# A change to a kernel

A Trainium2 kernel in Tile. Each change is traced through the code before it is run; then its result is given, and at the end why.

## The inputs

From the reference program:

~~~python
D_MODEL = 1024
BATCH = 1
SEQ = 1024
DEPTH = 1
GDN_HEADS = 8
GDN_HEAD_DIM = 128
GDN_WIDTH = GDN_HEADS * GDN_HEAD_DIM
CONV_K = 5
GLA_HEADS = 4
GLA_KEY_DIM = D_MODEL // 2
GLA_VAL_DIM = D_MODEL
GLA_HEAD_K = GLA_KEY_DIM // GLA_HEADS
GLA_HEAD_V = GLA_VAL_DIM // GLA_HEADS
GLA_GATE_RANK = 16
GLA_GATE_NORMALIZER = 16.0
CHUNK = 64
NORM_EPS = 1e-6
IN_SIZES = [
    3 * GDN_WIDTH,
    GDN_WIDTH,
    GDN_HEADS,
    GDN_HEADS,
    GDN_HEADS,
    GDN_HEADS,
    GLA_KEY_DIM,
    GLA_KEY_DIM,
    GLA_VAL_DIM,
    GLA_VAL_DIM,
    GLA_GATE_RANK,
    GLA_GATE_RANK,
    D_MODEL,
    D_MODEL,
]
N_IN = int(sum(IN_SIZES))
IN_SPLITS = [int(s) for s in np.cumsum(IN_SIZES)[:-1]]
kernel_name = "bidir_gdn_gla_gated_hybrid"
_drawn_inputs = setup_inputs
def setup_inputs(seed: int = 0) -> dict:
    key = jax.random.key(seed)
    ks = jax.random.split(key, 20)
    L, D = DEPTH, D_MODEL
    def nrm(k, shape, scale):
        return jax.random.normal(k, shape, jnp.float32) * scale
    def dt_bias(k):
        u = jax.random.uniform(k, (L, GDN_HEADS), jnp.float32)
        dt = jnp.exp(u * (math.log(0.1) - math.log(0.001)) + math.log(0.001))
        return dt + jnp.log(-jnp.expm1(-dt))
    def a_log(k):
        return jnp.log(jax.random.uniform(k, (L, GDN_HEADS), jnp.float32, 1.0, 16.0))
    return {
        "x": nrm(ks[0], (BATCH, SEQ, D), 1.0),
        "ln_pre_w": 1.0 + nrm(ks[1], (L, D), 0.02),
        "w_in": nrm(ks[2], (L, D, N_IN), D ** -0.5),
        "conv_w": nrm(ks[3], (L, CONV_K, 3 * GDN_WIDTH), CONV_K ** -0.5),
        "a_log_fwd": a_log(ks[4]),
        "a_log_bwd": a_log(ks[5]),
        "dt_bias_fwd": dt_bias(ks[6]),
        "dt_bias_bwd": dt_bias(ks[7]),
        "gdn_norm_w": 1.0 + nrm(ks[8], (L, GDN_HEAD_DIM), 0.02),
        "w_proj_gdn": nrm(ks[9], (L, GDN_WIDTH, D), GDN_WIDTH ** -0.5),
        "gk_w2_fwd": nrm(ks[10], (L, GLA_GATE_RANK, GLA_KEY_DIM), GLA_GATE_RANK ** -0.5),
        "gk_b2_fwd": nrm(ks[11], (L, GLA_KEY_DIM), 0.01),
        "gk_w2_bwd": nrm(ks[12], (L, GLA_GATE_RANK, GLA_KEY_DIM), GLA_GATE_RANK ** -0.5),
        "gk_b2_bwd": nrm(ks[13], (L, GLA_KEY_DIM), 0.01),
        "gla_norm_w": 1.0 + nrm(ks[14], (L, GLA_HEAD_V), 0.02),
        "w_proj_gla": nrm(ks[15], (L, GLA_VAL_DIM, D), GLA_VAL_DIM ** -0.5),
        "w_out": nrm(ks[16], (L, D, D), D ** -0.5),
        "ln_post_w": 1.0 + nrm(ks[17], (L, D), 0.02),
    }
def setup_inputs(seed=0):
    import zlib
    import numpy as np
    out = dict(_drawn_inputs(seed))
    spreads = {}
    factors = {'gdn_norm_w': 21.851,
     'gk_b2_fwd': 25.664,
     'gk_b2_bwd': 26.59,
     'gla_norm_w': 23.866,
     'ln_post_w': 12.016}
    for name, (base, spread) in spreads.items():
        noise = np.random.default_rng([zlib.crc32(name.encode()), seed]).standard_normal(out[name].shape)
        drawn = base * np.exp(spread * noise) if base else spread * noise
        out[name] = __import__('jax').numpy.asarray(drawn.astype(out[name].dtype))
    for name, factor in factors.items():
        out[name] = (out[name] * factor).astype(out[name].dtype)
    return out
~~~

## The kernel

This version passes the check below. Parts that the changes do not touch are left out, as marked.

~~~python
from contextlib import ExitStack, contextmanager
import concourse.bass as bass
import concourse.tile as tile
from concourse import mybir
from concourse._compat import with_exitstack
from concourse.act_sets import SETS
F32 = mybir.dt.float32
F32R = mybir.dt.float32r
AF = mybir.ActivationFunctionType
ALU = mybir.AluOpType
P = 128
T = 1024
D = 1024
NT = T // P
KD = D // P
KH = KD // 2
HA = 8
HB = 4
EPS = 1e-6
C_Z = 3072
C_AB = 4096
C_QB = 4128
C_KB = 4640
C_VB = 5152
C_GB = 6176
C_R = 7200
C_GA = 7232
C_GBT = 8256
WRAW, WSPLIT, XS, XP = 2, 4, 4, 3
A_ORDER = (1, 0, 2)
X_POOL = (1, 3, 5, 7)
LO_POOL = "azqv"
GA_AHEAD, GA_HEAD = 2, 2
GDN_FILL = [0, 0, 0, 0, 0, 0, 0, 13]
GLA_FILL = [1, 1, 1]
EXP_LN = [t.name for t in SETS].index("natural_log_exp_and_others")
SILU = [t.name for t in SETS].index("silu_and_others")
SQRT = [t.name for t in SETS].index("sqrt_and_others")
P_HEAD = 100000
P_Z = 115000
P_Y = 10000
P_DT = 12000
P_FILL = 10000000
CONSTS = {}
def const_array():
# ... lines 46 to 52 left out
    parts["il"] = f(k >= i)
    parts["su"] = f(k > i)
    parts["sl"] = f(k < i)
    cf = np.where(i >= 64, f((k >= 64) & (k <= i)), -f((k > i) & (k <= 63)))
# ... lines 57 to 66 left out
    for n, a in parts.items():
        CONSTS[n] = (off, a.shape[1])
        off += a.shape[1]
    return np.ascontiguousarray(np.concatenate(list(parts.values()), 1), dtype=np.float32)
@with_exitstack
def layer_kernel(
# ... lines 73 to 75 left out
    gdn_norm_w, w_proj_gdn, gk_w2_fwd, gk_b2_fwd, gk_w2_bwd, gk_b2_bwd,
    gla_norm_w, w_proj_gla, w_out, ln_post_w, consts, out,
):
    nc = tc.nc
# ... lines 80 to 82 left out
    PS = bass.MemoryType.PSUM
    const = ctx.enter_context(tc.tile_pool(name="const", bufs=1))
    small = ctx.enter_context(tc.tile_pool(name="small", bufs=2))
    wpool = ctx.enter_context(tc.tile_pool(name="wpool", bufs=2))
    gpool = ctx.enter_context(tc.tile_pool(name="gpool", bufs=2))
    hpool = ctx.enter_context(tc.tile_pool(name="hpool", bufs=1))
    dram = ctx.enter_context(tc.tile_pool(name="dram", bufs=1, space=bass.MemoryType.DRAM))
    pj = ctx.enter_context(tc.tile_pool(name="pj", bufs=2, space=PS))
    pg = ctx.enter_context(tc.tile_pool(name="pg", bufs=2, space=PS))
    psc = ctx.enter_context(tc.tile_pool(name="psc", bufs=1, space=PS))
    pacc = ctx.enter_context(tc.tile_pool(name="pacc", bufs=1, space=PS))
    @contextmanager
    def at(priority):
        before = tc.cur_priority
        tc.cur_priority = priority
        yield
        tc.cur_priority = before
    def bank(pool, tag, name):
        return pool.tile([P, 512], F32, tag=tag, name=name)
    def pool_mul(o, a, b):
        nc.vector.tensor_tensor(o, a, b, op=ALU.mult)
    def pool_add(o, a, b):
        nc.vector.tensor_tensor(o, a, b, op=ALU.add)
    def half(t):
        return slice(t * 512, t * 512 + 512)
    def by128(t):
        return t.rearrange("p (n i) -> p n i", i=P)
    def mm3(ps, lh, ll, rh, rl, n):
        steps = [(a, b, k) for k in range(n) for a, b in ((lh, rh), (lh, rl), (ll, rh))]
        for s, (a, b, k) in enumerate(steps):
            nc.tensor.matmul(ps, lhsT=a(k), rhs=b(k), start=(s == 0), stop=(s == len(steps) - 1))
    gdn_w = const.tile([P, 1], F32, name="gdn_w")
    gla_w = const.tile([P, 2], F32, name="gla_w")
    eps_t = {}
    for n, e in (("e6", EPS), ("eq", EPS * EPS * P), ("one", 1.0)):
        eps_t[n] = const.tile([P, 1], F32, name=f"eps_{n}")
        nc.gpsimd.memset(eps_t[n], e)
    hh = [hpool.tile([P, KD, 512], F32R, name=f"hh{i}") for i in range(2)]
    hl = [hpool.tile([P, KD, 512], F32R, name=f"hl{i}") for i in range(2)]
    oa_d, ob_d = (dram.tile([P, KD, T], F32, name=f"o{n}_d") for n in "ab")
    eg_d = dram.tile([2, HA, T], F32, name="eg_d")
    cr_d = dram.tile([HA, 2, T], F32, name="cr_d")
    z_d = dram.tile([P, HA, T], F32, name="z_d")
    r_d = dram.tile([32, T], F32, name="r_d")
    r3_d = dram.tile([2, 3, 17, T], F32, name="r3_d")
    w3_d = dram.tile([2, 3, 17, HB, 2, P], F32, name="w3_d")
    gt_d = [dram.tile([P, KD, T], F32, name=f"gt_d{i}") for i in range(2)]
    def split(src, hi, lo):
        nc.scalar.copy(hi, src)
        nc.vector.tensor_tensor(lo, src, hi.bitcast(F32), op=ALU.subtract)
    def load_w(src, cols, name, g):
        n = sum(w for _, w, _ in cols)
        kn = 512 // n
        raw = wpool.tile([P, kn, n], F32, tag="wraw", name=f"raw_{name}_{g}", bufs=WRAW)
# ... lines 137 to 139 left out
        hi = wpool.tile([P, kn, n], F32R, tag="whi", name=f"hi_{name}_{g}", bufs=WSPLIT)
        lo = wpool.tile([P, kn, n], F32R, tag="wlo", name=f"lo_{name}_{g}", bufs=WSPLIT)
# ... lines 142 to 153 left out
    def plan_gates(place, n):
        gate_at[place] = [left.pop(0) for _ in range(min(n, len(left)))]
        plan.extend(gate_of(i) for i in gate_at[place])
# ... lines 157 to 175 left out
    def load_ahead():
        while len(loaded) < min(used[0] + WSPLIT, len(halves)):
            n_, src_, cols_, g_ = halves[len(loaded)]
            loaded.append(load_w(src_, cols_, n_, g_))
    def next_w(name, g):
        u = used[0]
        assert halves[u][0] == name and halves[u][3] == g, (halves[u], name)
        load_ahead()
        used[0] += 1
        return loaded[u]
    def project_tokens(name, th, evac):
# ... lines 187 to 198 left out
        for b in range(2):
            evac(b, ps[b])
    def piece(ps, hi, lo, src, th, g, kn, cols=slice(0, 512)):
        for k in range(kn):
            kk = g * kn + k
            for a, b in ((hi, src[0]), (hi, src[1]), (lo, src[0])):
                nc.tensor.matmul(ps[:, cols], lhsT=a[:, k, :], rhs=b[th][:, kk, cols],
                                 start=kk == 0 and a is hi and b is src[0],
                                 stop=kk == KD - 1 and a is lo)
    def project(name, evac, src=None):
        ps = [bank(pj, "pj", f"pj_{name}_{th}") for th in range(2)]
        for g in range(2):
            hi, lo = next_w(name, g)
            for th in range(2):
                piece(ps[th], hi, lo, src or (hh, hl), th, g, KH)
        for th in range(2):
            evac(th, ps[th])
    def in_steps(name, ps, gn):
        w = [next_w(name, g) for g in range(gn)]
        def step(th, cols):
            for g in range(gn):
                piece(ps[th], *w[g], (hh, hl), th, g, KD // gn, cols)
        return [lambda th=th, c=c: step(th, slice(c, c + 256)) for th in range(2) for c in (0, 256)]
    def project_out(name, dst):
        def evac(th, ps):
            for c in range(2):
                g_ = gpool.tile([P, 256], F32, tag="gt", name=f"g{name}_{th}_{c}")
                nc.scalar.copy(g_, ps[:, 256 * c:256 * c + 256])
                nc.sync.dma_start(dst[:, half(th)][:, 256 * c:256 * c + 256], g_)
        project(name, evac)
    def gates(place):
        for i in gate_at[place]:
            project_out(f"t{i}", gt_d[i // KD][:, i % KD])
    mconst_cm = tc.tile_pool(name="mconst", bufs=1)
    mconst = mconst_cm.__enter__()
    o_y, _ = CONSTS["yinit"]
    o_c, _ = CONSTS["cf"]
    call = mconst.tile([P, CONSTS["su"][0]], F32, name="call")
    cw = mconst.tile([P, 24, 5], F32, name="cw")
    def cst(n):
        o, w = CONSTS[n]
        return call[:, o:o + w]
    ident = cst("ident")
    mask = (cst("iu"), cst("il"))
    oi, _ = CONSTS["iu"]
    mask2 = call[:, oi:oi + 256].rearrange("p (d i) -> p d i", d=2)
    def table(n):
        tc.keep_in_program_order(nc.scalar.add_instruction(mybir.InstLoadActFuncSet(
            name=nc.get_next_instruction_name(), engine=mybir.EngineType.Activation, ins=[], outs=[],
            act_func_set_id=n)))
    def exp_ln_table():
        table(EXP_LN)
    table(SQRT)
    with tc.tile_pool(name="xpool", bufs=2) as xpool:
        xt = [xpool.tile([P, D], F32, tag="xt", name=f"xt{t}", bufs=NT) for t in range(NT)]
        wpre = xpool.tile([P, D], F32, tag="wpre", name="wpre", bufs=1)
        cwn = xpool.tile([5, 3 * D], F32, name="cwn", tag="cwn", bufs=1)
        for t in range(4):
            nc.sync.dma_start(xt[t], x[t * P:(t + 1) * P, :])
            if t == 0:
                nc.sync.dma_start(wpre, ln_pre_w.broadcast_to([P, D]))
                nc.sync.dma_start(call, consts[:, :CONSTS["su"][0]])
        r_x = {}
        def stats(t):
            sq = xpool.tile([P, D], F32, tag="xq", name=f"sq{t}")
            ss, r = (xpool.tile([P, 1], F32, tag=n, name=f"{n}{t}", bufs=NT) for n in ("ssx", "rx"))
            i = nc.scalar.activation(sq, xt[t], AF.Square, accum_out=ss)
            if t < 4:
                tc.keep_in_program_order(i)
            tc.keep_in_program_order(nc.scalar.activation(r, ss, AF.Sqrt, bias=eps_t["e6"][:, 0:1], scale=1.0 / D))
            nc.vector.reciprocal(r, r)
            r_x[t] = r
        pts = {}
        def scaled(t):
            xs = xpool.tile([P, D], F32, tag="xs", name=f"xs{t}", bufs=XS)
            if t in X_POOL:
                nc.gpsimd.tensor_tensor(xs, xt[t], wpre, op=ALU.mult)
                nc.vector.tensor_scalar(xs, xs, r_x[t], None, op0=ALU.mult)
            else:
                nc.vector.scalar_tensor_tensor(xs, xt[t], r_x[t], wpre, op0=ALU.mult, op1=ALU.mult)
            pts[t] = [bank(*((psc, f"s{g}") if t % 2 else (pg, "g")), f"pt{t}_{g}") for g in range(2)]
            for g in range(2):
                for j in range(4):
                    k = 4 * g + j
                    nc.tensor.transpose(pts[t][g][:, j * P:(j + 1) * P], xs[:, k * P:(k + 1) * P], ident)
        def halves_of(t):
            for g in range(2):
                sl = (slice(None), slice(4 * g, 4 * g + 4), slice((t % 4) * P, (t % 4 + 1) * P))
                split(by128(pts[t][g]), hh[t // 4][sl], hl[t // 4][sl])
        for t in range(4):
            stats(t)
# ... lines 290 to 306 left out
        ps_sm = [pacc.tile([64, 512], F32, tag=f"o{th}", name=f"pj_sm_{th}") for th in range(2)]
        ps_a = [bank(pj, "pj", f"pj_first_{th}") for th in range(2)]
        sm_steps = in_steps("sm", ps_sm, 1)
# ... lines 310 to 318 left out
    SC = [P, 2, HA, NT]
    be = mconst.tile(SC, F32, name="be")
    nb = mconst.tile(SC, F32, name="nb")
    ev = mconst.tile([P, 2, 3, HA, NT], F32, name="ev")
    nE = mconst.tile(SC, F32, name="nE")
    def scan_gates(pool):
        ta_, tb_, tc_ = (pool.tile([P, 512], F32, tag="t2", name=f"scr{i}", bufs=4) for i in range(3))
        part = lambda t, o, n: t[:, o * P:(o + n) * P]
        v4 = lambda t: t.rearrange("p (d h n) -> p d h n", h=HA, n=NT)
        alog = tc_[:, 0:2 * HA].rearrange("p (d h) -> p d h", h=HA)
        dtb = tc_[:, 2 * HA:4 * HA].rearrange("p (d h) -> p d h", h=HA)
        for d, (al, dt) in enumerate(((a_log_fwd, dt_bias_fwd), (a_log_bwd, dt_bias_bwd))):
            nc.scalar.dma_start(alog[:, d, :], al.broadcast_to([P, HA]))
            nc.scalar.dma_start(dtb[:, d, :], dt.broadcast_to([P, HA]))
        smT = pool.tile([64, T], F32, tag="osq", name="smT", bufs=1)
        stl = pool.tile([P, 2, P], F32, tag="stl", name="stl", bufs=1)
        nc.scalar.dma_start(stl, consts[:, CONSTS["su"][0]:CONSTS["su"][0] + 2 * P].rearrange("p (d i) -> p d i", d=2))
        mid = pool.tile([P, 2, 130], F32, tag="t2", name="mid", bufs=4)
        nc.scalar.dma_start(mid, consts[:, o_c:o_c + 260].rearrange("p (d i) -> p d i", d=2))
        strict = [stl[:, d] for d in range(2)]
        ones = part(tb_, 3, 1)
        nc.gpsimd.memset(ones, 1.0)
        for th in range(2):
            nc.vector.tensor_copy(smT[:, half(th)], ps_sm[th])
        nc.sync.dma_start(r_d, smT[0:32])
        pab = bank(pg, "g", "pab")
# ... lines 345 to 350 left out
        av = v4(part(tb_, 0, 1))
        nc.vector.tensor_tensor(av, ab[:, 0:2], dtb.unsqueeze(3).broadcast_to(SC), op=ALU.add)
        sp = v4(part(tb_, 1, 1))
        lb = v4(part(tc_, 1, 1))
        for o, v in ((sp, av), (lb, ab[:, 2:4])):
            nc.scalar.activation(o, v, AF.Abs)
            nc.scalar.activation(o, o, AF.Exp, scale=-1.0)
            nc.scalar.activation(o, o, AF.Ln, bias=eps_t["one"][:, 0:1])
        nc.vector.scalar_tensor_tensor(fl(sp), fl(av), 0.0, fl(sp), op0=ALU.max, op1=ALU.add)
        nc.vector.scalar_tensor_tensor(fl(lb), fl(ab[:, 2:4]), 0.0, fl(lb), op0=ALU.min, op1=ALU.subtract)
        nc.scalar.activation(be, lb, AF.Exp)
        nc.scalar.activation(alog, alog, AF.Exp)
        lg = v4(part(tb_, 2, 1))
        nc.vector.tensor_tensor(lg, sp, alog.unsqueeze(3).broadcast_to(SC), op=ALU.mult)
        nc.vector.tensor_scalar(lg, lg, -1.0, None, op0=ALU.mult)
        psg = bank(pg, "g", "psg")
        for d in range(2):
            rhs = lg[:, d].rearrange("p h n -> p (h n)")
            for q, m in enumerate((mask[d], strict[d], ones)):
                o = (d * 3 + q) * 64
                nc.tensor.matmul(psg[:, o:o + 64], lhsT=m, rhs=rhs, start=True, stop=True)
            o = 384 + d * 64
            nc.tensor.matmul(psg[:, o:o + 64], lhsT=mid[:, d, :P], rhs=rhs, start=True, stop=True)
        nc.scalar.activation(ev, psg[:, :384].rearrange("p (d q h n) -> p d q h n", d=2, q=3, h=HA), AF.Exp)
        nc.vector.tensor_scalar(nE, ev[:, :, 0], -1.0, None, op0=ALU.mult)
        cm = part(ta_, 0, 1)
        nc.vector.tensor_scalar(cm, psg[:, 384:512], 16.0, None, op0=ALU.mult)
        nc.vector.tensor_tensor(fl(nb), fl(lb), cm, op=ALU.subtract)
        peg = bank(pg, "g", "peg")
        for d in range(2):
            nc.tensor.transpose(peg[:64, d * P:(d + 1) * P], ev[:, d, 0].rearrange("p h n -> p (h n)"), ident)
            nc.tensor.transpose(peg[:64, (2 + d) * P:(3 + d) * P], cm[:, d * 64:d * 64 + 64], ident)
        eg = pool.tile([64, 4, P], F32, tag="t2", name="eg", bufs=4)
# ... lines 384 to 388 left out
    def finish(o_ps, wcol, rs, zs, o, dst, kc):
        pool_mul(zs, rs, zs)
        for sl, ps in o_ps:
            nc.vector.scalar_tensor_tensor(o[:, sl], ps, wcol, zs[:, sl], op0=ALU.mult, op1=ALU.mult)
        nc.sync.dma_start(dst[:, kc], o)
    def rs_of(sq, pair, lhsT, eps, name, banks):
        for i, b in enumerate(banks):
            pm = bank(*b, f"pm_{name}_{i}")
            if pair is None:
                nc.tensor.matmul(pm, lhsT=lhsT, rhs=sq[:, half(i)], start=True, stop=True)
            else:
                split(sq[:, half(i)], *pair)
                nc.tensor.matmul(pm, lhsT=lhsT, rhs=pair[0], start=True, stop=False)
                nc.tensor.matmul(pm, lhsT=lhsT, rhs=pair[1], start=False, stop=True)
            nc.scalar.activation(sq[:, half(i)], pm, AF.Ln, bias=eps_t[eps][:, 0:1])
        return nc.scalar.activation(sq, sq, AF.Exp, scale=-0.5)
    U = 2 * NT
    FW, BW = slice(0, NT), slice(NT, U)
    B32 = lambda b: slice(32 * b, 32 * b + 32)
    H64 = (slice(0, 64), slice(64, 128))
    def gdn_project(h, pool):
        a = [pool.tile([P, T], F32, tag=f"a{j}", name=f"{'qkv'[j]}{h}", bufs=2) for j in range(3)]
        silu = lambda t: tc.keep_in_program_order(nc.scalar.activation(t, t, AF.Silu))
        for j in A_ORDER:
            xp = pool.tile([P, T + 4], F32, tag="xp", name=f"xp{j}_{h}", bufs=XP)
            nc.gpsimd.memset(xp[:, 0:2], 0.0)
            nc.gpsimd.memset(xp[:, T + 2:T + 4], 0.0)
            evac = lambda th, ps: nc.scalar.copy(xp[:, 2 + th * 512:2 + th * 512 + 512], ps)
            if h == 0 and j == A_ORDER[0]:
                evac(0, ps_a[0])
                for i in range(2, 4):
                    a_steps[i]()
                evac(1, ps_a[1])
            else:
                project(f"a{j}_{h}", evac)
            ct = j * 8 + h
            if j == 0:
                nc.scalar.mul(a[j], xp[:, 0:T], cw[:, ct, 0:1])
            else:
                nc.vector.tensor_scalar(a[j], xp[:, 0:T], cw[:, ct, 0:1], None, op0=ALU.mult)
            for k in range(1, 5):
                nc.vector.scalar_tensor_tensor(a[j], xp[:, k:k + T], cw[:, ct, k:k + 1], a[j], op0=ALU.mult, op1=ALU.add)
            if h == 0 and j == A_ORDER[0]:
                table(SILU)
                silu(a[j])
                exp_ln_table()
        if h == 0:
            table(SILU)
            for j in A_ORDER[1:]:
                silu(a[j])
            exp_ln_table()
            with at(P_FILL):
                project_out("z0", z_d[:, 0])
            return a
        project_out(f"z{h}", z_d[:, h])
        zs[h - 1] = gdn_z(h - 1, pool)
        table(SILU)
        for t in a + [zs[h - 1]]:
            silu(t)
        exp_ln_table()
        return a
    zs = {}
    def gla_stacks(pool):
        t2 = lambda n, dt=F32: pool.tile([64, 512], dt, tag="t2", name=n, bufs=4)
        w2 = t2("w2")
        nc.gpsimd.memset(w2, 0.0)
        zero = t2("zero")
        nc.gpsimd.memset(zero, 0.0)
        for d, (w, b) in enumerate(((gk_w2_fwd, gk_b2_fwd), (gk_w2_bwd, gk_b2_bwd))):
            nc.sync.dma_start(w2[32 * d:32 * d + 16, :], w[0])
            nc.sync.dma_start(w2[32 * d + 16:32 * d + 17, :], b)
        wh, wl = t2("w2h", F32R), t2("w2l", F32R)
        split(w2, wh, wl)
        heads = lambda t: t.rearrange("r (h c) -> r h c", h=HB)
        for d in range(2):
            rows = slice(32 * d, 32 * d + 17)
            for i, w in enumerate((wh, wh, wl)):
                nc.sync.dma_start(w3_d[d, i, :, :, d], heads(w[rows].bitcast(F32)))
                nc.sync.dma_start(w3_d[d, i, :, :, 1 - d], heads(zero[0:17]))
        for th in range(2):
            r = t2(f"r{th}")
            nc.gpsimd.memset(r, 1.0)
            for d in range(2):
                nc.sync.dma_start(r[32 * d:32 * d + 16], r_d[16 * d:16 * d + 16, half(th)])
            rh, rl = t2(f"r{th}h", F32R), t2(f"r{th}l", F32R)
            split(r, rh, rl)
            for d in range(2):
                for i, a in enumerate((rh, rl, rh)):
                    nc.sync.dma_start(r3_d[d, i, :, half(th)], a[32 * d:32 * d + 17].bitcast(F32))
    def gdn_z(h, pool):
        z = pool.tile([P, T], F32, tag="zs", name=f"zs{h}", bufs=1)
        nc.sync.dma_start(z, z_d[:, h])
        return z
    def gdn_decay(h, pool):
        dt = pool.tile([P, U, P], F32, tag="dt", name=f"dt{h}", bufs=2)
        nc.sync.dma_start(dt.rearrange("p u i -> p (u i)"),
                          cr_d[h:h + 1].rearrange("h d t -> h (d t)").broadcast_to([P, 2 * T]))
        for d in range(2):
            s = 1 - 2 * d
            us = slice(d * NT, (d + 1) * NT)
            nc.gpsimd.affine_select(dt[:, us], dt[:, us], pattern=[[0, NT], [s, P]], compare_op=ALU.is_ge,
                                    fill=-1e30, base=0, channel_multiplier=-s)
        return dt
    def gdn_inverse(h, pool, sm, qkv, dt):
        qT, kT, vT = qkv
        t2 = lambda n, shape: pool.tile(shape, F32, tag="t2", name=f"{n}{h}", bufs=4)
        ktok = pool.tile([P, T], F32, tag="ktok", name=f"ktok{h}", bufs=2)
        vtok = vT
        n2 = sm.tile([P, NT], F32, tag="n2", name=f"n2_{h}")
        for g in range(2):
            pk = bank(pg, "g", f"pk{h}_{g}")
            for j in range(4):
                n = 4 * g + j
                nc.tensor.transpose(pk[:, j * P:(j + 1) * P], kT[:, n * P:(n + 1) * P], ident)
            nc.scalar.copy(ktok[:, half(g)], pk)
            for j in range(4):
                n = 4 * g + j
                sq = pk[:, j * P:(j + 1) * P]
                nc.scalar.activation(sq, sq, AF.Square, accum_out=n2[:, n:n + 1])
        rk2 = sm.tile([P, NT], F32, tag="rk2", name=f"rk2_{h}")
        nk = sm.tile([P, NT], F32, tag="nk", name=f"nk_{h}")
        nc.vector.tensor_scalar(n2, n2, EPS, None, op0=ALU.add)
        nc.vector.reciprocal(rk2, n2)
        c1 = sm.tile([P, 2, NT], F32, tag="c1", name=f"c1_{h}")
        c2 = sm.tile([P, 2, NT], F32, tag="c2", name=f"c2_{h}")
        tc.keep_in_program_order(nc.scalar.activation(nk, n2, AF.Ln))
        bias = sm.tile([P, 2, NT], F32, tag="bias", name=f"bias_{h}")
        nc.vector.tensor_tensor(bias, nb[:, :, h], nk.unsqueeze(1).broadcast_to([P, 2, NT]), op=ALU.subtract)
        nc.vector.tensor_tensor(c1, be[:, :, h], rk2.unsqueeze(1).broadcast_to([P, 2, NT]), op=ALU.mult)
        nc.vector.tensor_tensor(c2, c1, ev[:, :, 1, h], op=ALU.mult)
        for g in range(2):
            for d in range(2):
                for n in range(4 * g, 4 * g + 4):
                    u = d * NT + n
                    nc.scalar.activation(dt[:, u], dt[:, u], AF.Exp, bias=bias[:, d, n:n + 1])
        um = pool.tile([P, U, P], F32, tag="um", name=f"um{h}", bufs=2)
        for g in range(2):
            pk = bank(pg, "g", f"pgr{h}_{g}")
            for j in range(4):
                ns = slice((4 * g + j) * P, (4 * g + j + 1) * P)
                nc.tensor.matmul(pk[:, j * P:(j + 1) * P], lhsT=kT[:, ns], rhs=kT[:, ns], start=True, stop=True)
            for d in range(2):
                us = slice(d * NT + 4 * g, d * NT + 4 * g + 4)
                nc.vector.tensor_tensor(um[:, us], by128(pk), dt[:, us], op=ALU.mult)
        ul = t2("ul", [P, 32, U])
        uc = t2("uc", [P, NT, 32])
        for b in range(4):
            nc.scalar.copy(ul[B32(b), :, FW], um[B32(b), FW, B32(b)].rearrange("p u i -> p i u"))
            nc.vector.transpose(uc[B32(b)], um[B32(b), BW, B32(b)])
        nc.vector.tensor_copy(ul[:, :, BW], uc.rearrange("p u i -> p i u"))
        ul2 = pool.tile([P, 32, 32], F32, tag="ul2", name=f"ulb{h}", bufs=1)
        nc.vector.transpose(ul2, ul.unsqueeze(2).broadcast_to([P, 32, 2, U]))
        yl = t2("yl", [P, 32, 16])
        nc.gpsimd.dma_start(yl.rearrange("p r s -> p (r s)"), consts[:, o_y:o_y + 512])
        for i in range(31, 0, -1):
            for par in range(2):
# ... lines 545 to 548 left out
                tmp = sm.tile([P, 31 * 8], F32, tag=f"tmp{par}", name=f"tmp{h}_{i}_{par}", bufs=1)
                tv = tmp[:, :i * w_].rearrange("p (r s) -> p r s", s=w_)
                yv = yl.rearrange("p r (s e) -> p e r s", e=2)[:, par, :, s0:]
                nc.vector.tensor_tensor(tv, ul2[:, i, 0:i].unsqueeze(2).broadcast_to([P, i, w_]),
                                        yv[:, i].unsqueeze(1).broadcast_to([P, i, w_]), op=ALU.mult)
                nc.vector.tensor_tensor(yv[:, 0:i], yv[:, 0:i], tv, op=ALU.subtract)
        yt = t2("yt", [P, 16, 32])
        nc.vector.tensor_copy(yt, yl.rearrange("p r s -> p s r"))
        yt2 = t2("ytb", [P, 16, 2, 16])
        nc.vector.transpose(yt2.rearrange("p s h u -> p (s h u)"), yt.rearrange("p s r -> p (s r)"))
        yq = t2("yq", [P, U, 32])
        nc.vector.tensor_copy(yq.rearrange("p u (s h) -> p s h u", h=2), yt2)
        xq = t2("xq", [P, U, 32])
        nc.vector.transpose(xq.rearrange("p u i -> p (u i)"), yq.rearrange("p u i -> p (u i)"))
        ysrc = lambda d: yq if d == 0 else xq
        xsrc = lambda d: xq if d == 0 else yq
        us_of = (FW, BW)
        for d in range(2):
            for b in range(4):
                nc.scalar.copy(um[B32(b), us_of[d], B32(b)], ysrc(d)[B32(b), us_of[d], :])
        xa = t2("xa", [P, NT, 64])
        nc.gpsimd.memset(xa, 0.0)
        nc.vector.tensor_copy(xa[B32(0), :, 0:32], xq[B32(0), FW, :])
# ... lines 572 to 576 left out
        for d in range(2):
            for a, e in pairs[d]:
                for n in range(NT):
                    u = d * NT + n
                    nc.tensor.matmul(p1[B32(e), n * 32:n * 32 + 32], lhsT=um[B32(a), u, B32(e)],
                                     rhs=xsrc(d)[B32(a), u, :], start=True, stop=True)
        p1s = t2("p1s", [P, NT, 32])
        nc.vector.tensor_scalar(p1s.rearrange("p n i -> p (n i)"), p1[:, :256], -1.0, None, op0=ALU.mult)
        py = bank(pg, "g", f"py_{h}")
        for d in range(2):
            for a, e in pairs[d]:
                for n in range(NT):
                    u = d * NT + n
                    nc.tensor.matmul(py[B32(a), n * 32:n * 32 + 32], lhsT=p1s[B32(e), n, :],
                                     rhs=um[B32(e), u, B32(e)], start=True, stop=True)
        px = bank(pg, "g", f"px_{h}")
        for d, e in ((0, 1), (1, 2)):
            for n in range(NT):
                u = d * NT + n
                nc.tensor.matmul(px[B32(e), n * 32:n * 32 + 32], lhsT=um[B32(e), u, B32(e)],
                                 rhs=p1s[B32(e), n, :], start=True, stop=True)
        v32 = lambda ps: ps[:, :256].rearrange("p (n i) -> p n i", i=32)
        for d in range(2):
            for a, e in pairs[d]:
                (nc.vector.tensor_copy, nc.scalar.copy)[d](um[B32(a), us_of[d], B32(e)], v32(py)[B32(a)])
        nc.vector.tensor_copy(xa[B32(1), :, 0:32], v32(px)[B32(1)])
        nc.vector.tensor_copy(xa[B32(2), :, 32:64], v32(px)[B32(2)])
        p2 = bank(pg, "g", f"p2_{h}")
        for d in range(2):
            a, e = H64[d], H64[1 - d]
            for n in range(NT):
                nc.tensor.matmul(p2[e, n * 64:n * 64 + 64], lhsT=um[a, d * NT + n, e], rhs=xa[a, n, :],
                                 start=True, stop=True)
        p2s = t2("p2s", [P, NT, 64])
        nc.scalar.mul(p2s.rearrange("p n i -> p (n i)"), p2, -1.0)
        p3 = bank(pg, "g", f"p3_{h}")
        for d in range(2):
            a, e = H64[d], H64[1 - d]
            for n in range(NT):
                nc.tensor.matmul(p3[a, n * 64:n * 64 + 64], lhsT=p2s[e, n, :], rhs=um[e, d * NT + n, e],
                                 start=True, stop=True)
        for d in range(2):
            a, e = H64[d], H64[1 - d]
            (nc.vector.tensor_copy, nc.scalar.copy)[d](um[a, us_of[d], e], p3[a].rearrange("p (n i) -> p n i", i=64))
        tc.keep_in_program_order(nc.scalar.activation(nk, nk, AF.Exp, scale=0.5))
        for g in range(2):
            pv = bank(pg, "g", f"pv{h}_{g}")
            for j in range(4):
                n = 4 * g + j
                nc.tensor.transpose(pv[:, j * P:(j + 1) * P], vT[:, n * P:(n + 1) * P], ident)
            nc.vector.tensor_tensor(by128(vtok[:, half(g)]), by128(pv),
                                    nk[:, 4 * g:4 * g + 4].unsqueeze(2).broadcast_to([P, 4, P]), op=ALU.mult)
        for g in range(2):
            pk = bank(pg, "g", f"pkq{h}_{g}")
            for j in range(4):
                ns = slice((4 * g + j) * P, (4 * g + j + 1) * P)
                nc.tensor.matmul(pk[:, j * P:(j + 1) * P], lhsT=kT[:, ns], rhs=qT[:, ns], start=True, stop=True)
            for d in range(2):
                us = slice(d * NT + 4 * g, d * NT + 4 * g + 4)
                nc.vector.tensor_tensor(dt[:, us], by128(pk), dt[:, us], op=ALU.mult)
        return dt, um, ktok, vtok, c2
    def gdn_scan(h, pool, sm, qkv, dt, um, ktok, vtok, c2):
        qT, kT, _ = qkv
        qes = []
        for d in range(2):
            qe = pool.tile([P, T], F32, tag="qe", name=f"qe{d}_{h}", bufs=2)
            nc.sync.dma_start(qe, eg_d[d, h:h + 1, :].broadcast_to([P, T]))
            nc.vector.tensor_tensor(qe, qe, qT, op=ALU.mult)
            qes.append(qe)
        osq = pool.tile([P, T], F32, tag="osq", name=f"osq{h}", bufs=1)
        nc.scalar.activation(osq, qT, AF.Square, scale=P * EPS ** 0.5)
        po = [bank(pacc, f"o{g}", f"po{h}_{g}") for g in range(2)]
        po_n = lambda n: po[n // 4][:, (n % 4) * P:(n % 4 + 1) * P]
        S = [None, None]
# ... lines 651 to 655 left out
        def add_o(n, lhsT, rhs):
            b = n // 4
            count[b] += 1
            nc.tensor.matmul(po_n(n), lhsT=lhsT, rhs=rhs, start=count[b] == 1, stop=count[b] == len(todo[b]))
        for s in range(NT):
            un = [(0, s), (1, NT - 1 - s)]
            pc = [bank(psc, f"s{d}", f"psc{h}_{d}_{s}") for d in range(2)]
            r, vn, vd = [None] * 2, [None] * 2, [None] * 2
            for d, n in un:
                ns = slice(n * P, (n + 1) * P)
                if s == 0:
                    r[d] = vtok[:, ns]
                else:
                    nc.tensor.matmul(pc[d][:, 0:P], lhsT=kT[:, ns], rhs=S[d], start=True, stop=True)
                    r[d] = sm.tile([P, P], F32, tag=f"r{d}", name=f"r{h}_{d}_{s}", bufs=1)
                    nc.vector.scalar_tensor_tensor(r[d], pc[d][:, 0:P], nE[:, d, h, n:n + 1], vtok[:, ns],
                                                   op0=ALU.mult, op1=ALU.add)
            for d, n in un:
                nc.tensor.matmul(pc[d][:, P:2 * P], lhsT=um[:, d * NT + n], rhs=r[d], start=True, stop=True)
                if s < NT - 1:
                    vd[d] = sm.tile([P, P], F32, tag=f"vd{d}", name=f"vd{h}_{d}_{s}", bufs=1)
                    nc.vector.tensor_scalar(vd[d], pc[d][:, P:2 * P], c2[:, d, n:n + 1], None, op0=ALU.mult)
                vn[d] = sm.tile([P, P], F32, tag=f"vn{d}", name=f"vn{h}_{d}_{s}", bufs=1)
                nc.scalar.copy(vn[d], pc[d][:, P:2 * P])
            S0 = list(S)
            if s < NT - 1:
                for d, n in un:
                    ns = slice(n * P, (n + 1) * P)
                    nc.tensor.matmul(pc[d][:, 2 * P:3 * P], lhsT=ktok[:, ns], rhs=vd[d], start=True, stop=True)
                    S[d] = sm.tile([P, P], F32, tag=f"S{d}", name=f"S{h}_{d}_{s}")
                    if s == 0:
                        nc.vector.tensor_copy(S[d], pc[d][:, 2 * P:3 * P])
                    else:
                        nc.vector.scalar_tensor_tensor(S[d], S0[d], ev[:, d, 2, h, n:n + 1], pc[d][:, 2 * P:3 * P],
                                                       op0=ALU.mult, op1=ALU.add)
            for d, n in un:
                ns = slice(n * P, (n + 1) * P)
                if s > 0:
                    add_o(n, S0[d], qes[d][:, ns])
                add_o(n, vn[d], dt[:, d * NT + n])
        if h == HA - 1:
            zs[h] = gdn_z(h, pool)
            table(SILU)
            tc.keep_in_program_order(nc.scalar.activation(zs[h], zs[h], AF.Silu))
            exp_ln_table()
        o = pool.tile([P, T], F32, tag="qe", name=f"o{h}", bufs=2)
# ... lines 702 to 706 left out
    with tc.tile_pool(name="gdn", bufs=1) as pool, tc.tile_pool(name="gdns", bufs=2) as sm:
        scan_gates(pool)
        o128 = mconst.tile([P, P], F32, name="o128")
        nc.gpsimd.memset(o128, 1.0 / 128)
        with at(P_HEAD):
            dt = gdn_decay(0, pool)
        qkv = gdn_project(0, pool)
        for h in range(HA):
            with at(P_HEAD * (h + 1) + P_Y):
                inv = gdn_inverse(h, pool, sm, qkv, dt)
            if h < HA - 1:
                with at(P_HEAD * (h + 1) + P_DT):
                    dt = gdn_decay(h + 1, pool)
            cur = qkv
            with at(P_FILL + P_HEAD * (h + 1)):
                if h < HA - 1:
                    qkv = gdn_project(h + 1, pool)
            with at(P_FILL + P_HEAD * (h + 1)):
                gates(("gdn", h))
# ... lines 726 to 728 left out
            with at(P_HEAD * (h + 1) + P_Z):
                gdn_scan(h, pool, sm, cur, *inv)
    tc.cur_priority = P_FILL + P_HEAD * (HA + 2)
    def gla_project(h, pool):
        qk = [pool.tile([P, T], F32, tag=f"qk{j}", name=f"qk{j}_b{h}", bufs=1) for j in range(2)]
        project(f"q{h}", lambda th, ps: nc.scalar.mul(qk[0][:, half(th)], ps, P ** -0.5))
        project(f"k{h}", lambda th, ps: nc.vector.tensor_copy(qk[1][:, half(th)], ps))
        return qk
    def gla_values(h, pool):
        vt = pool.tile([P, NT, 256], F32, tag="vt", name=f"vt{h}", bufs=1)
        for th in range(2):
            def evac(b, ps):
                n = 4 * th + 2 * b
                (nc.scalar.copy, nc.vector.tensor_copy)[b](vt[:, n:n + 2].rearrange("p n e -> p (n e)"), ps)
            project_tokens(f"v{h}_{th}", th, evac)
        return vt
    def gla_gates(h, pool):
        gs = pool.tile([P, 2, T], F32, tag="gs", name=f"gs{h}", bufs=1)
        for e in range(2):
            project(f"g{h}_{e}", lambda th, ps: nc.scalar.copy(gs[:, e, half(th)], ps))
        return gs
    def gla_t8(h, pool, n):
        return pool.tile([P, U, P], F32, tag="t8", name=f"{n}{h}", bufs=4)
    def gla_decay(h, pool, sm, r3, w3):
        gk = gla_t8(h, pool, "gk")
        for g in range(4):
            pz = bank(pg, "g", f"pz{h}_{g}")
            for j in range(2):
                n = 2 * g + j
                nc.tensor.matmul(pz[:, j * 256:(j + 1) * 256], lhsT=r3[:, n * P:(n + 1) * P],
                                 rhs=w3[:, h * 256:(h + 1) * 256], start=True, stop=True)
            e = sm.tile([P, 512], F32, tag="ge", name=f"ge{h}_{g}")
            nc.scalar.activation(e, pz, AF.Abs)
            nc.scalar.activation(e, e, AF.Exp, scale=-1.0)
            nc.scalar.activation(e, e, AF.Ln, bias=eps_t["one"][:, 0:1])
            nc.vector.scalar_tensor_tensor(gk[:, 4 * g:4 * g + 4].rearrange("p u c -> p (u c)"), pz, 0.0, e,
                                           op0=ALU.min, op1=ALU.subtract)
        return gk
    def gla_keys(h, pool, sm, gk, qk, cg):
        qT, kT = qk
        qq, kk = gla_t8(h, pool, "qq"), gla_t8(h, pool, "kk")
        ex = sm.tile([P, U, 2], F32, tag="ex", name=f"ex{h}")
        for d in range(2):
            for n0, cnt in ((0, 3), (3, 3), (6, 2)):
                pc = bank(pg, "g", f"pc{h}_{d}_{n0}")
                pcv = pc[:, :cnt * 130].rearrange("p (u i) -> p u i", i=130)
                for j in range(cnt):
                    u = d * NT + n0 + j
                    nc.tensor.matmul(pcv[:, j, :], lhsT=gk[:, 2 * (n0 + j) + d], rhs=cg[:, d], start=True, stop=True)
                us = slice(d * NT + n0, d * NT + n0 + cnt)
                cs = slice(n0 * P, (n0 + cnt) * P)
                e1 = sm.tile([P, 3 * P], F32, tag="e1", name=f"e1_{h}_{d}_{n0}")
                e2 = sm.tile([P, 3 * P], F32, tag="e2", name=f"e2_{h}_{d}_{n0}", bufs=1)
                e1v = e1[:, :cnt * P].rearrange("p (u i) -> p u i", i=P)
                e2v = e2[:, :cnt * P].rearrange("p (u i) -> p u i", i=P)
                nc.scalar.activation(e1v, pcv[:, :, 0:P], AF.Exp)
                nc.scalar.activation(e2v, pcv[:, :, 0:P], AF.Exp, scale=-1.0)
                nc.scalar.copy(ex[:, us, :], pcv[:, :, P:P + 2])
                nc.vector.tensor_tensor(qq[:, us], e1v, by128(qT[:, cs]), op=ALU.mult)
                pool_mul(kk[:, us], e2v, by128(kT[:, cs]))
        cd = sm.tile([P, U], F32, tag="cd", name=f"cd{h}")
# ... lines 790 to 793 left out
        ktok = gla_t8(h, pool, "ktokb")
# ... lines 795 to 799 left out
        am = pool.tile([P, NT, P], F32, tag="am", name=f"am_b{h}", bufs=1)
        for g in range(4):
# ... lines 802 to 807 left out
            ta = sm.tile([P, 2, 2, P], F32, tag="ta", name=f"ta{h}_{g}")
# ... lines 809 to 811 left out
    def gla_scan(h, pool, sm, o256, vt, gs, qq, kk, cd, ktok, am):
        sb = pool.tile([P, U, 256], F32, tag="sb", name=f"sb{h}", bufs=1)
# ... lines 814 to 829 left out
        for g in range(2):
# ... lines 831 to 843 left out
            ob_tile = lambda e, n, dt=F32: pool.tile([P, 512], dt, tag=f"ob{e}", name=f"ob{h}_{g}_{n}", bufs=1)
            sq = [pool.tile([P, 512], F32, tag=f"sq{e}", name=f"sq{e}_{h}_{g}", bufs=1) for e in range(2)]
# ... lines 846 to 853 left out
    late_cm = tc.tile_pool(name="late", bufs=2 * GA_AHEAD, side="right")
    late = late_cm.__enter__()
    gates_a = []
    def gate_a(m, where, tag="ga", bufs=2 * GA_AHEAD):
        ga = []
        for th in range(2):
            g_ = where.tile([P, 512], F32, tag=tag, name=f"ga{m}_{th}", bufs=bufs)
            nc.sync.dma_start(g_, gt_d[0][:, m, half(th)])
            i = nc.scalar.activation(g_, g_, AF.Sigmoid)
            tc.keep_in_program_order(i)
            ga.append(g_)
        return ga
    with tc.tile_pool(name="gla", bufs=1) as pool, tc.tile_pool(name="glas", bufs=2) as sm:
        r3 = pool.tile([102, T], F32R, name="r3")
        nc.scalar.dma_start(r3.bitcast(F32), r3_d.rearrange("d i r t -> (d i r) t"))
        w3 = pool.tile([102, HB * 256], F32R, name="w3")
        nc.scalar.dma_start(w3.bitcast(F32), w3_d.rearrange("d i r h e c -> (d i r) (h e c)"))
        o256 = pool.tile([P, P], F32R, name="o256")
        one = gpool.tile([P, 256], F32, name="one", tag="gt")
        nc.gpsimd.memset(one, 1.0 / 256)
        nc.gpsimd.tensor_copy(o256, one[:, :P])
        cg = pool.tile([P, 2, 130], F32, name="cg")
# ... lines 876 to 894 left out
        def load_pair(dst, src, pool, tag):
            for k in range(KD):
                for th in range(2):
                    st = pool.tile([P, 512], F32, tag=tag, name=f"st_{k}_{th}", bufs=2)
                    nc.scalar.dma_start(st, src[:, k, half(th)])
                    split(st, dst[0][th][:, k, :], dst[1][th][:, k, :])
        load_pair((hh, hl), oa_d, sm, "ge")
    mconst_cm.__exit__(None, None, None)
    fp = ctx.enter_context(tc.tile_pool(name="fp", bufs=1))
# ... lines 904 to 907 left out
        def evac_a(th, ps):
            with at(0):
                nc.vector.tensor_tensor(ga[th], ga[th], ps, op=ALU.mult)
            nc.sync.dma_start(gt_d[0][:, m, half(th)], ga[th])
        project(f"y0_{m}", evac_a)
    late_cm.__exit__(None, None, None)
    big = lambda n, dt=F32R: fp.tile([P, KD, 512], dt, tag="ob", name=n, bufs=4)
# ... lines 915 to 918 left out
    def load_wo(c, hi, lo):
        for k in range(KD):
            raw = wpool.tile([P, 512], F32, tag="wraw", name=f"raw_o{c}_{k}", bufs=WRAW)
            nc.sync.dma_start(raw, wov[:, k, c * 512:(c + 1) * 512])
            split(raw, hi[:, k, :], lo[:, k, :])
        wo[c] = hi, lo
    for m in range(KD):
        def evac_b(th, ps):
            ya = fp.tile([P, 512], F32, tag="ya", name=f"ya{m}_{th}", bufs=2)
            nc.sync.dma_start(ya, gt_d[0][:, m, half(th)])
            gb = fp.tile([P, 512], F32, tag="gb", name=f"gb{m}_{th}", bufs=2)
            nc.sync.dma_start(gb, gt_d[1][:, m, half(th)])
            nc.scalar.activation(gb, gb, AF.Sigmoid)
            nc.vector.tensor_tensor(gb, gb, ps, op=ALU.mult)
            pool_add(gb, gb, ya)
            split(gb, hh[th][:, m, :], hl[th][:, m, :])
        project(f"y1_{m}", evac_b, ob)
        if m == 0:
            load_wo(0, *[fp.tile([P, KD, 512], F32R, name=f"wo0_{i}") for i in range(2)])
    load_wo(1, big("wo1_0"), big("wo1_1"))
    o0 = big("o0", F32)
    xr = fp.tile([P, 4, D], F32, tag="ob", name="xr", bufs=4)
    wpost = fp.tile([P, D], F32, name="wpost")
    nc.scalar.dma_start(wpost, ln_post_w.broadcast_to([P, D]))
    ss = const.tile([P, 2, NT], F32, name="ss_out")
    def out_piece(t, c, cols, pool, tag):
        th, tt = t // 4, slice((t % 4) * P, (t % 4 + 1) * P)
        ps = pool.tile([P, 512], F32, tag=tag, name=f"pout{t}_{c}_{cols.start}")[:, :cols.stop - cols.start]
        mm3(ps, lambda k: hh[th][:, k, tt], lambda k: hl[th][:, k, tt],
            lambda k: wo[c][0][:, k, cols], lambda k: wo[c][1][:, k, cols], KD)
        return ps
    def squares(ps, acc, name):
        junk = fp.tile([P, 512], F32, tag="gb", name=f"oj{name}", bufs=2)
        nc.scalar.activation(junk[:, :ps.shape[-1]], ps, AF.Square, accum_out=acc)
# ... lines 953 to 957 left out
    for t in range(NT):
        xv = xr[:, t % 4, :]
        nc.sync.dma_start(xv, x[t * P:(t + 1) * P, :])
        ot = fp.tile([P, 512], F32, tag="ya", bufs=2, name=f"ot{t}")
# ... lines 962 to 969 left out
        r = small.tile([P, 1], F32, tag="rx", name=f"ro{t}")
# ... lines 971 to 975 left out
_INS = ['x', 'ln_pre_w', 'w_in', 'conv_w', 'a_log_fwd', 'a_log_bwd', 'dt_bias_fwd', 'dt_bias_bwd',
        'gdn_norm_w', 'w_proj_gdn', 'gk_w2_fwd', 'gk_b2_fwd', 'gk_w2_bwd', 'gk_b2_bwd',
        'gla_norm_w', 'w_proj_gla', 'w_out', 'ln_post_w']
_OUTS = [((1, 1024, 1024), 'float32')]
def kernel(**inputs):
# ... lines 981 to 989 left out
    for name, a in given.items():
        arrays[f"in_{name}_dram"] = a
        args.append(nc.dram_tensor(f"in_{name}_dram", a.shape, _mybir.dt.from_np(a.dtype), kind="ExternalInput").ap())
    for i, (shape, dtype) in enumerate(_OUTS):
        dt = _mybir.dt.from_np(_np.dtype(dtype))
        args.append(nc.dram_tensor(f"out_{i}_dram", shape, dt, kind="ExternalOutput").ap())
# ... lines 996 to 1000 left out
~~~

## The check

Each version is built for the chip and then run in the instruction-level simulator with its race detector on. The run must end, and the outputs must be finite and agree with the reference within bounds. A version can fail by a data race, a semaphore race, a deadlock, NaN or inf, wrong values, a read of memory that it has not written, or a refusal by the build. The simulator fills memory that was never written with NaN and refuses most reads of bytes that still belong to an earlier tile. Tile gives a tile its slot at its first write; tiles of one tag take their slots in the order in which the code first writes them, while other ready work may be reordered; a deadlock over slots is found when the kernel is built. The race detector takes semaphore waits and drains, with what follows from them, as order. Queue order serves between TensorE's matmuls and transposes, except in the row-tile case below; on another engine it does not order a compute instruction's write after an earlier compute instruction's read, whatever the distance. It also counts as data races, when nothing orders them, two engines on one PSUM bank and 32-partition quadrant, reads included; two matmuls from different row tiles of one tiling mode into one bank and quadrant; and two Pool instructions in which different Q7 cores both read or both write the same 16 partitions, the cores being counted from each operand's start partition. A wait on an engine's compute instruction covers its earlier compute instructions. Most reads of SBUF or PSUM bytes last written under another tensor's name are refused, padding included.

## Change 1, to the kernel above

~~~diff
--- before.py
+++ after.py
@@ -26,7 +26,8 @@
 C_R = 7200
 C_GA = 7232
 C_GBT = 8256
-WRAW, WSPLIT, XS, XP = 2, 4, 4, 3
+WRAW, WSPLIT, XS, XP = 2, 4, 4, 2
+A_BUFS = (2, 3, 3)
 A_ORDER = (1, 0, 2)
 X_POOL = (1, 3, 5, 7)
 LO_POOL = "azqv"
@@ -331,11 +332,10 @@
             nc.scalar.dma_start(alog[:, d, :], al.broadcast_to([P, HA]))
             nc.scalar.dma_start(dtb[:, d, :], dt.broadcast_to([P, HA]))
         smT = pool.tile([64, T], F32, tag="osq", name="smT", bufs=1)
-        stl = pool.tile([P, 2, P], F32, tag="stl", name="stl", bufs=1)
-        nc.scalar.dma_start(stl, consts[:, CONSTS["su"][0]:CONSTS["su"][0] + 2 * P].rearrange("p (d i) -> p d i", d=2))
-        mid = pool.tile([P, 2, 130], F32, tag="t2", name="mid", bufs=4)
-        nc.scalar.dma_start(mid, consts[:, o_c:o_c + 260].rearrange("p (d i) -> p d i", d=2))
-        strict = [stl[:, d] for d in range(2)]
+        msk = pool.tile([P, 4, P], F32, tag="t2", name="msk", bufs=4)
+        nc.scalar.dma_start(msk[:, 0:2], consts[:, CONSTS["su"][0]:CONSTS["su"][0] + 2 * P].rearrange("p (d i) -> p d i", d=2))
+        nc.scalar.dma_start(msk[:, 2:4], consts[:, o_c:o_c + 260].rearrange("p (d i) -> p d i", d=2)[:, :, :P])
+        strict, mid = ([msk[:, 2 * q + d] for d in range(2)] for q in range(2))
         ones = part(tb_, 3, 1)
         nc.gpsimd.memset(ones, 1.0)
         for th in range(2):
@@ -370,7 +370,7 @@
                 o = (d * 3 + q) * 64
                 nc.tensor.matmul(psg[:, o:o + 64], lhsT=m, rhs=rhs, start=True, stop=True)
             o = 384 + d * 64
-            nc.tensor.matmul(psg[:, o:o + 64], lhsT=mid[:, d, :P], rhs=rhs, start=True, stop=True)
+            nc.tensor.matmul(psg[:, o:o + 64], lhsT=mid[d], rhs=rhs, start=True, stop=True)
         nc.scalar.activation(ev, psg[:, :384].rearrange("p (d q h n) -> p d q h n", d=2, q=3, h=HA), AF.Exp)
         nc.vector.tensor_scalar(nE, ev[:, :, 0], -1.0, None, op0=ALU.mult)
         cm = part(ta_, 0, 1)
@@ -407,7 +407,7 @@
     B32 = lambda b: slice(32 * b, 32 * b + 32)
     H64 = (slice(0, 64), slice(64, 128))
     def gdn_project(h, pool):
-        a = [pool.tile([P, T], F32, tag=f"a{j}", name=f"{'qkv'[j]}{h}", bufs=2) for j in range(3)]
+        a = [pool.tile([P, T], F32, tag=f"a{j}", name=f"{'qkv'[j]}{h}", bufs=A_BUFS[j]) for j in range(3)]
         silu = lambda t: tc.keep_in_program_order(nc.scalar.activation(t, t, AF.Silu))
         for j in A_ORDER:
             xp = pool.tile([P, T + 4], F32, tag="xp", name=f"xp{j}_{h}", bufs=XP)
@@ -488,6 +488,8 @@
             us = slice(d * NT, (d + 1) * NT)
             nc.gpsimd.affine_select(dt[:, us], dt[:, us], pattern=[[0, NT], [s, P]], compare_op=ALU.is_ge,
                                     fill=-1e30, base=0, channel_multiplier=-s)
+            for n in range(NT):
+                nc.scalar.activation(dt[:, d * NT + n], dt[:, d * NT + n], AF.Exp, bias=nb[:, d, h, n:n + 1])
         return dt
     def gdn_inverse(h, pool, sm, qkv, dt):
         qT, kT, vT = qkv
@@ -511,25 +513,20 @@
         nc.vector.reciprocal(rk2, n2)
         c1 = sm.tile([P, 2, NT], F32, tag="c1", name=f"c1_{h}")
         c2 = sm.tile([P, 2, NT], F32, tag="c2", name=f"c2_{h}")
-        tc.keep_in_program_order(nc.scalar.activation(nk, n2, AF.Ln))
-        bias = sm.tile([P, 2, NT], F32, tag="bias", name=f"bias_{h}")
-        nc.vector.tensor_tensor(bias, nb[:, :, h], nk.unsqueeze(1).broadcast_to([P, 2, NT]), op=ALU.subtract)
         nc.vector.tensor_tensor(c1, be[:, :, h], rk2.unsqueeze(1).broadcast_to([P, 2, NT]), op=ALU.mult)
         nc.vector.tensor_tensor(c2, c1, ev[:, :, 1, h], op=ALU.mult)
-        for g in range(2):
-            for d in range(2):
-                for n in range(4 * g, 4 * g + 4):
-                    u = d * NT + n
-                    nc.scalar.activation(dt[:, u], dt[:, u], AF.Exp, bias=bias[:, d, n:n + 1])
         um = pool.tile([P, U, P], F32, tag="um", name=f"um{h}", bufs=2)
         for g in range(2):
             pk = bank(pg, "g", f"pgr{h}_{g}")
             for j in range(4):
                 ns = slice((4 * g + j) * P, (4 * g + j + 1) * P)
                 nc.tensor.matmul(pk[:, j * P:(j + 1) * P], lhsT=kT[:, ns], rhs=kT[:, ns], start=True, stop=True)
-            for d in range(2):
-                us = slice(d * NT + 4 * g, d * NT + 4 * g + 4)
-                nc.vector.tensor_tensor(um[:, us], by128(pk), dt[:, us], op=ALU.mult)
+            for j in range(4):
+                n = 4 * g + j
+                for d in range(2):
+                    u = d * NT + n
+                    nc.vector.scalar_tensor_tensor(um[:, u], pk[:, j * P:(j + 1) * P], rk2[:, n:n + 1], dt[:, u],
+                                                   op0=ALU.mult, op1=ALU.mult)
         ul = t2("ul", [P, 32, U])
         uc = t2("uc", [P, NT, 32])
         for b in range(4):
@@ -618,7 +615,8 @@
         for d in range(2):
             a, e = H64[d], H64[1 - d]
             (nc.vector.tensor_copy, nc.scalar.copy)[d](um[a, us_of[d], e], p3[a].rearrange("p (n i) -> p n i", i=64))
-        tc.keep_in_program_order(nc.scalar.activation(nk, nk, AF.Exp, scale=0.5))
+        tc.keep_in_program_order(nc.scalar.activation(nk, n2, AF.Ln))
+        nc.scalar.activation(nk, nk, AF.Exp, scale=0.5)
         for g in range(2):
             pv = bank(pg, "g", f"pv{h}_{g}")
             for j in range(4):
@@ -634,8 +632,8 @@
             for d in range(2):
                 us = slice(d * NT + 4 * g, d * NT + 4 * g + 4)
                 nc.vector.tensor_tensor(dt[:, us], by128(pk), dt[:, us], op=ALU.mult)
-        return dt, um, ktok, vtok, c2
-    def gdn_scan(h, pool, sm, qkv, dt, um, ktok, vtok, c2):
+        return dt, um, ktok, vtok, rk2, c2
+    def gdn_scan(h, pool, sm, qkv, dt, um, ktok, vtok, rk2, c2):
         qT, kT, _ = qkv
         qes = []
         for d in range(2):
@@ -676,7 +674,7 @@
                     vd[d] = sm.tile([P, P], F32, tag=f"vd{d}", name=f"vd{h}_{d}_{s}", bufs=1)
                     nc.vector.tensor_scalar(vd[d], pc[d][:, P:2 * P], c2[:, d, n:n + 1], None, op0=ALU.mult)
                 vn[d] = sm.tile([P, P], F32, tag=f"vn{d}", name=f"vn{h}_{d}_{s}", bufs=1)
-                nc.scalar.copy(vn[d], pc[d][:, P:2 * P])
+                nc.scalar.mul(vn[d], pc[d][:, P:2 * P], rk2[:, n:n + 1])
             S0 = list(S)
             if s < NT - 1:
                 for d, n in un:
~~~

### Trace

1. Hunks in order.
 - XP goes 3 to 2 (tag "xp"). A_BUFS gives tags a0, a1, a2 2, 3, 3 slots.
 - `scan_gates`: "stl" and `mid` become one `msk` [P,4,P] in tag "t2". The psg matmul takes `mid[d]`.
 - `gdn_decay`: 16 ScalarE Exps per head, in place on dt, bias from `nb`.
 - `gdn_inverse`: the early Ln, the `bias` tile and the old Exps go. um is formed by 16 `scalar_tensor_tensor` over pk, rk2 and dt. The Ln of n2 moves down, and the Exp of nk is no longer kept in order.
 - `rk2` is returned. `vn` is pc times rk2.

2. Space first. Net per-partition growth: two slots of 1024 F32 give +8192. One xp slot of 4112 B padded to 32 gives -4128, stl gives -1024, bias gives -128. That is +2912 B, so the visible total at the gdn stage is worth adding.
 - Outer pools: hpool 4×16384 = 65536. wpool 2×2048 + 8×2048 = 20480. gpool 2×1024 = 2048. const 5×32 + 64 for `ss_out` = 224. small "rx" 64.
 - mconst: call (ident, iu, il, if nothing else precedes su) 1536, cw 480, be, nb, nE 1536, ev 1536, o128 512, giving 5600.
 - gdn: a-tiles 8×4096 = 32768, xp 2×4128 = 8256, dt 16384, um 16384, t2 8192, osq 4096, zs 4096, ktok 8192, ul2 4096, qe 8192, giving 110656.
 - gdns: n2, rk2, nk 192; c1, c2 256; tmp 1984; r, vd, vn 3072; S 2048, giving 7552.
 - Sum: 65536+20480+2048+224+64+5600+110656+7552 = 212160. The Trainium skill's SBUF page gives about 208 KiB usable. About 700 B remain.
 The call width and lines 702 to 706 are left out, so a small tile there would matter. The printed tags fit.

3. `msk`. In t2 the tiles ta_, tb_, tc_, msk fill four slots, and `eg` is fifth, as with `mid` before. 4×P F32 is 2048 B, the slot size. `eg` is written after the peg transposes, and msk's last readers are the psg matmuls, which precede them, so a slot falls free without waiting on eg. Indices: strict is msk[:,0], msk[:,1]; mid is msk[:,2], msk[:,3]. The generator evaluates each inner list while q is 0, then 1. The second DMA takes `[:, :, :P]` of a (2,130) view, shape [P,2,128], equal to `msk[:, 2:4]`. The two DMAs cover all four blocks, so every lhsT byte is written under msk. Same values as `mid[:, d, :P]`.

4. xp with two slots. For head h the three xp tiles are j=1, 0, 2. The third waits for the readers of the first: a[1]'s multiply and four multiply-adds. Those need only xp, the conv weights in `cw` and a[1]'s slot. With three slots, a1 of head h+1 needs no release from scan(h). a0 keeps two slots: head h+1 takes the slot of head h-1, last read in scan(h-1), which does not depend on project(h+1). No cycle appears.

5. dt Exps. Is `nb` written first? `nc.vector.tensor_tensor(fl(nb), fl(lb), cm, ...)` is in `scan_gates`, traced before `gdn_decay(0)`. The bias `nb[:, d, h, n:n+1]` is [P,1] in SBUF, legal. Pool's `affine_select` on `dt[:, us]` precedes the Exps on those blocks; Tile tracks Pool to ScalarE. For d=0 blocks 0 to 7, for d=1 blocks 8 to 15: all 16 are covered. Filled cells give exp(-1e30 + nb) = 0. Kept cells previously had exponent L + nb - ln n2; now L + nb, a decay plus the log of a sigmoid. The decay factors are at most one, assuming the omitted cr lines hold the matching cumulative term, so there is no overflow.

6. dt slots. dt(h+1) takes dt(h-1)'s slot, last read by `add_o(n, vn[d], dt[...])` in scan(h-1). The new Exps wait on that through the DMA and select. scan(h-1) does not need dt(h+1), so the wait ends.

7. Activation tables: may an unkept Exp of dt(h+1) land between `table(SILU)` and `exp_ln_table()`? Previously `bias` depended on a kept Ln, which held these Exps after that Ln. That tie is gone. However, `rs_of`'s Ln and `scan_gates`' Exp and Ln are also shown without a direct keep. The skill's ScalarE page says a missing function gives garbage without a fault, and also that a back-end pass puts a load before every activation that needs one. By that pass the placement costs a reload rather than a value. How the builder treats the manual loads is not printed, so this stays a residual risk.

8. um. `scalar_tensor_tensor(um[:, u], pk[:, j*P:...], rk2[:, n:n+1], dt[:, u])`: one tensor input in PSUM, one in SBUF, a [P,1] scalar in SBUF; legal on VectorE. Blocks: g=0, j=0, d=0 gives u=0, n=0; g=1, j=3, d=1 gives u=15, n=7. All 16 are written. The value is gram·exp(L+nb)/(n2+eps), on the key-token partition, where the old bias also sat. It equals the former product up to rounding.

9. The output path. dt becomes kq·exp(L+nb), missing 1/n2 on partition k. `vn` is lhsT with the same token partition and now carries rk2[:, n:n+1], so the contraction restores the factor exactly once. Does the state path count it twice? `vd[d]` reads `pc[d][:, P:2*P]`, not vn, with c2 = be·rk2·ev as before. The factor appears once there too. For s=7, vd is skipped and vn still written. vn has no other printed consumer.

10. `nc.scalar.mul(vn, psum, AP)`: the scale is a [P,1] operand, the form `nc.scalar.mul(a[j], ..., cw[:, ct, 0:1])` already uses. VectorE's vd and ScalarE's vn read the same bank; in both versions Tile's same-bank tracking puts a semaphore between them.

11. Lifetimes. rk2(h) has two slots and now lasts through scan(h). rk2(h+2) waits for scan(h), and that scan needs nothing from inverse(h+2). n2 is live until the later Ln; only the EPS add rewrites it, before both readers. nk is written by the Ln, then Exp(0.5·) gives sqrt(n2), read for vtok afterwards. The data dependence orders Ln and Exp without the keep. The kept Ln(h) still precedes project(h+1)'s silus in trace order, so the kept chain has no backward edge.

12. Weighing. The algebra balances, the operands are legal and the waits end. The riskiest new access is the Exp on dt in `gdn_decay`, closed for data by the `nb` write in `scan_gates` and the select before it. What remains is the margin of about 700 B with a few lines omitted, and table placement. The forecast is a pass.

Verdict before the run: it passes the check (chance of passing: 82 in 100).

### Result

The version passed the check. It also gave the right result on a Trainium2 chip.

## Why change 1 passed

A near version deadlocked:

~~~text
DeadlockException: Deadlock detected!
Tile scr0_540 (needed by I-565, InstTensorCopy from kernel.py::349) is waiting for a slot of tag 't2' of pool 'gdn' (bufs=4); all of that tag's slots are held by mid_550, scr1_541, scr2_542, stl_548.
Tile zs1_2666 (needed by I-2667, InstDMACopy from kernel.py::481) is waiting for a slot of tag 'zs' of pool 'gdn' (bufs=1); all of that tag's slots are held by zs0_1678.
Tile osq1_2680 (needed by I-2681, InstActivation from kernel.py::646) is waiting for a slot of tag 'osq' of pool 'gdn' (bufs=1); all of that tag's slots are held by osq0_1692.
[cut]
~~~

From that version to this one:

~~~diff
--- before.py
+++ after.py
@@ -333,9 +333,8 @@
             nc.scalar.dma_start(dtb[:, d, :], dt.broadcast_to([P, HA]))
         smT = pool.tile([64, T], F32, tag="osq", name="smT", bufs=1)
-        stl = pool.tile([P, 2, P], F32, tag="t2", name="stl", bufs=4)
-        nc.scalar.dma_start(stl, consts[:, CONSTS["su"][0]:CONSTS["su"][0] + 2 * P].rearrange("p (d i) -> p d i", d=2))
-        mid = pool.tile([P, 2, 130], F32, tag="t2", name="mid", bufs=4)
-        nc.scalar.dma_start(mid, consts[:, o_c:o_c + 260].rearrange("p (d i) -> p d i", d=2))
-        strict = [stl[:, d] for d in range(2)]
+        msk = pool.tile([P, 4, P], F32, tag="t2", name="msk", bufs=4)
+        nc.scalar.dma_start(msk[:, 0:2], consts[:, CONSTS["su"][0]:CONSTS["su"][0] + 2 * P].rearrange("p (d i) -> p d i", d=2))
+        nc.scalar.dma_start(msk[:, 2:4], consts[:, o_c:o_c + 260].rearrange("p (d i) -> p d i", d=2)[:, :, :P])
+        strict, mid = ([msk[:, 2 * q + d] for d in range(2)] for q in range(2))
         ones = part(tb_, 3, 1)
         nc.gpsimd.memset(ones, 1.0)
@@ -372,5 +371,5 @@
                 nc.tensor.matmul(psg[:, o:o + 64], lhsT=m, rhs=rhs, start=True, stop=True)
             o = 384 + d * 64
-            nc.tensor.matmul(psg[:, o:o + 64], lhsT=mid[:, d, :P], rhs=rhs, start=True, stop=True)
+            nc.tensor.matmul(psg[:, o:o + 64], lhsT=mid[d], rhs=rhs, start=True, stop=True)
         nc.scalar.activation(ev, psg[:, :384].rearrange("p (d q h n) -> p d q h n", d=2, q=3, h=HA), AF.Exp)
         nc.vector.tensor_scalar(nE, ev[:, :, 0], -1.0, None, op0=ALU.mult)
~~~

The change gives up the separate "stl" tag, so the place most easily broken is tag 't2' with its four slots in `scan_gates`. First writes take them in code order: tc_ (the `alog` DMA), `msk`, tb_ (`memset(ones, 1.0)`), then ta_. The line that keeps this at four is `msk = pool.tile([P, 4, P], F32, tag="t2", name="msk", bufs=4)`: both mask pairs fill one slot of 2048 B. `eg` comes fifth, but the psg matmuls, the last readers of `msk`, need nothing from `eg`.

The near version kept `stl` and `mid` as two tiles in t2. Its message names exactly that: scr0_540 waits while mid_550, scr1_541, scr2_542 and stl_548 hold the slots. scr0 is ta_, and I-565, a tensor copy, is its first write. That line is left out; likely it makes `ab`, which feeds `av`, `sp`, `lg` and then the matmuls that would release stl and mid. The zs1_2666 and osq1_2680 lines are likely consequences further down. The deciding rule, a slot held from first write to last reader and deadlock found at build, comes from the stated check and the message. The kernel before was protected by stl having its own tag.

On the values, `vn` times `rk2[:, n:n + 1]` restores the factor taken out of dt, while vd already has it in c2.

The trace in hindsight. The forecast was right. Step 3 decided it: ta_, tb_, tc_ and msk make four, with `eg` fifth and free to wait. It did not show that a separate `mid` and `stl` would starve ta_, and step 12 ranked the dt Exp as riskiest instead. Recounted: +2912 B growth, 110656 B in gdn, 7552 B in gdns, 212160 B in total, about 700 B below the usable 208 KiB or so. Step 2's total leans on left-out lines (the call width, 702 to 706), and step 5's bound on overflow on the unseen cr lines. The build settles that space suffices; the simulator and chip results settle, for these inputs, the overflow and step 7's table-placement doubt.

To carry over. When one moves a tile from its own tag into a shared one, list the tag's tiles in first-write order and check that the reads that would free a slot need nothing, directly or through other work, from the tile that waits for it. Here merging two mask tiles into one kept the count at four.
